# A change to a kernel

A Trainium2 kernel in raw Bass. Each change is traced through the code before it is run; then its result is given, and at the end why.

## The inputs

From the reference program:

~~~python
D_MODEL = 2048
BATCH = 1
SEQ = 256
DEPTH = 1
DEC_BATCH = 8
DEC_SEQ = 1
PAST_LEN = 2048
PAGE_SIZE = 128
NSA_HEADS = 16
NSA_KV_HEADS = 2
NSA_GROUP = NSA_HEADS // NSA_KV_HEADS
NSA_DH = 64
CMP_BLOCK = 32
CMP_STRIDE = 16
CMP_SPAN = CMP_BLOCK // CMP_STRIDE
CMP_HIDDEN = 64
SEL_BLOCK = 64
SEL_TOPK = 16
SEL_FORCE = 1.0e6
NSA_WINDOW = 512
DIL_PAIRS = ((128, 1), (512, 4), (2048, 16))
DIL_GROUPS = len(DIL_PAIRS)
DIL_HPG = 4
DIL_HEADS = DIL_GROUPS * DIL_HPG
DIL_DH = 128
ROPE_THETA = 500000.0
ROPE_FRACTION = 4
RMS_EPS = 1e-6
D_FF = ((8 * D_MODEL + 3 * 256 - 1) // (3 * 256)) * 256
Q_BLOCK = 128
NEG_INF = -1e30
NSA_Q_W = NSA_HEADS * NSA_DH
NSA_KV_W = 3 * 2 * NSA_KV_HEADS * NSA_DH
NSA_GATE_W = 3 * NSA_HEADS
DIL_QKV_W = 3 * DIL_HEADS * DIL_DH
MERGE_W = 2 * D_MODEL
PROJ_W = NSA_Q_W + NSA_KV_W + NSA_GATE_W + DIL_QKV_W + MERGE_W
DIL_OUT_W = DIL_HPG * DIL_DH
kernel_name = 'adaln_nsa_dilated_parallel_decoder_step'
~~~

The reference program's inputs, by name, type and shape:

~~~text
x_prompt: float32 [1, 256, 2048]
x_sample: float32 [8, 1, 2048]
cache_cmp_kv: float32 [1, 160, 128, 2, 2, 64]
cache_sel_kv: float32 [1, 160, 128, 2, 2, 64]
cache_win_kv: float32 [1, 8, 512, 2, 2, 64]
cache_dil1_kv: float32 [1, 8, 128, 2, 4, 128]
cache_dil2_kv: float32 [1, 8, 512, 2, 4, 128]
cache_dil3_kv: float32 [1, 8, 2048, 2, 4, 128]
page_table: int32 [8, 16]
c_prompt: float32 [1, 2048]
c_sample: float32 [8, 2048]
w_ada: float32 [1, 2048, 12288]
b_ada: float32 [1, 12288]
norm1_g: float32 [1, 2048]
w_in: float32 [1, 2048, 10544]
cmp_w1: float32 [1, 2, 32, 64, 64]
cmp_w2: float32 [1, 2, 64, 64]
cmp_pe: float32 [1, 2, 32, 64]
w_br_nsa: float32 [1, 1024, 2048]
w_br_dil: float32 [1, 512, 2048]
w_out: float32 [1, 2048, 2048]
norm2_g: float32 [1, 2048]
w_gate: float32 [1, 2048, 5632]
w_up: float32 [1, 2048, 5632]
w_down: float32 [1, 5632, 2048]
normf_g: float32 [2048]
~~~

## The kernel

This version passes the check below. Parts that the changes do not touch are left out, as marked.

~~~python
from contextlib import ExitStack
import numpy as np
import concourse.bass as bass
import concourse.mybir as mybir
from concourse.alu_op_type import AluOpType as ALU
F32 = mybir.dt.float32
F32R = mybir.dt.float32r
I32 = mybir.dt.int32
U32 = mybir.dt.uint32
ACT = mybir.ActivationFunctionType
AX = mybir.AxisListType
P = 128
# ... lines 13 to 15 left out
TP, B = 256, 8
# ... lines 17 to 28 left out
NG, HG, DD = 3, 4, 128
DHEADS = NG * HG
# ... lines 31 to 37 left out
CW = 256
SLOT = KT * CW
# ... lines 40 to 42 left out
CONST = {}
S0 = "newmask"
_c = 0
for _n, _w in (("ident", P), ("ones", P), ("part8", 8), ("cos_nsa", T), ("sin_nsa", T),
# ... lines 47 to 54 left out
CONST_A = CONST["cos_nsa"][0]
def constants():
# ... lines 57 to 61 left out
    put("ident", np.eye(P))
# ... lines 63 to 115 left out
class Signal:
    def __init__(self, sem, seen):
        self.sem, self.seen, self.marks, self.n = sem, seen, {}, 0
    def mark(self, *key, by=1):
        self.n += by
        if key:
            assert key not in self.marks, key
            self.marks[key] = self.n
        return self.sem, by
    def at(self, *key):
        if self.seen is None:
            return self.sem, 1
        return self.sem, self.seen[key]
# ... lines 129 to 146 left out
def program(nc, i_, o_, ctx, seen):
    signals = {}
    def sem(name):
        return ctx.enter_context(nc.semaphore(name))
# ... lines 151 to 153 left out
    WORDS = 53192
    mem_at = -(-nc.sbuf_base // 32) * 32
    mem = ctx.enter_context(nc.sbuf_tensor("mem", [P, WORDS], F32))
# ... lines 157 to 162 left out
    def part(words, at=None):
# ... lines 164 to 166 left out
        assert a + words <= WORDS, (a + words, WORDS)
        return mem[:, a:a + words]
# ... lines 169 to 174 left out
    ident, ones = const("ident"), const("ones")
# ... lines 176 to 179 left out
    xT0 = top[0]
# ... lines 181 to 189 left out
    ring0 = top[0]
    part(3 * SLOT)
    region = top[0]
    def slot(s, k=KT, n=CW):
        a = ring0 + s * SLOT if s < 3 else fourth
        return piece(a, SLOT, F32)[:, 0:k * n].rearrange("p (k n) -> p k n", n=n)
# ... lines 196 to 201 left out
    tmV0 = top[0]
    tmV = part(QT * DHEADS * P).rearrange("p (q j f) -> p q j f", q=QT, j=DHEADS)
    tmS = part(30 * P).rearrange("p (j f) -> p j f", f=P)
# ... lines 205 to 209 left out
    assert top[0] == CMP0 + 2 * 16 * 64
    w2 = part(2 * 64).rearrange("p (s e) -> p s e", e=64)
    peT = part(32)
    cmp_all = mem[:, CMP0:top[0]]
    assert top[0] == CMP0 + CMP_W
# ... lines 215 to 218 left out
    EW = 8 * P
    E = part(2 * EW).rearrange("p (u k) -> p u k", u=2)
    PT = [part(4 * P), tmp.rearrange("p j t -> p (j t)")[:, 4 * P:8 * P]]
    rt = mem[:, at0 + 1024:at0 + 1024 + 2 * T].rearrange("p (j t) -> p j t", t=T)
    stage = mem[:, at0:at0 + 1024].rearrange("p (u q f) -> p u q f", u=2, q=QT)
    ctop = at0
    cbsh = mem[:, ctop:ctop + 508]
    chid = mem[:, ctop + 508:ctop + 1016]
    cgl = mem[:, ctop + 1016:ctop + 1524]
    kTcP = mem[:, tmV0:tmV0 + 512].rearrange("p (j n) -> p j n", j=4)
    pbsh, phid, pgl = (mem[:, tmV0 + 512 + 64 * n:tmV0 + 576 + 64 * n].rearrange("p (j n) -> p j n", j=4) for n in range(3))
    pgv = mem[:, tmV0 + 704:tmV0 + 704 + 4 * NBP]
# ... lines 231 to 233 left out
    cmp_pt = mem[:, cos_at:cos_at + 8 * P].rearrange("p (q f) -> p q f", q=QT)
    class Zone:
        def __init__(self, a, words):
            self.a, self.end = a, a + words
        def take(self, words):
            a = self.a
            self.a += words
            assert self.a <= self.end, (self.a, self.end)
            return a
    def at(a, words):
        return mem[:, a:a + words]
    z_qk, z_dqk = Zone(qk0, (G + 3) * T), Zone(dqk0, 2 * DHEADS * T)
    z_tmn, z_tmv = Zone(dqk0 + 2 * DHEADS * T, QT * 6 * P), Zone(tmV0, QT * DHEADS * P)
    z_tmp, z_const, z_at = Zone(rstd0 + T, 4 * T), Zone(CONST_A, CONST["rowsel"][0] - CONST_A), Zone(at0, 2 * EW + 4 * P)
    slot3 = z_dqk.take(4096)
    c_sample = at(z_tmv.take(CONST["before"][0] - CONST_P), CONST["before"][0] - CONST_P)
    qb = at(z_tmv.take(B * 32), B * 32).rearrange("p (b r) -> p b r", r=32)
    qz = at(z_tmv.take(DHEADS * 64), DHEADS * 64).rearrange("p (j x) -> p j x", x=64)
    dqnew = at(z_tmv.take(96), 96).rearrange("p (j b) -> p j b", b=B)
    dknew = at(z_tmv.take(96), 96).rearrange("p (j b) -> p j b", b=B)
    knew = at(z_tmv.take(16), 16).rearrange("p (j b) -> p j b", b=B)
    pcmp, ptc = at(z_tmv.take(P), P), at(z_tmv.take(P), P)
    imp = at(z_tmv.take(4 * NSEL), 4 * NSEL)
    ranks = at(z_tmv.take(4 * NSEL), 4 * NSEL).rearrange("p (j i) -> p j i", i=NSEL)
    selx = at(z_tmv.take(P), P).rearrange("p (c j) -> p c j", c=4)
    am = at(z_tmv.take(P), P).rearrange("p (c j) -> p c j", c=4)
    gx = at(z_tmv.take(192), 192)
    gate12 = at(z_tmv.take(12), 12).rearrange("p (c r) -> p c r", r=3)
    stat_m, stat_d = (at(z_tmv.take(8), 8).rearrange("p (c r) -> p c r", r=2) for n in range(2))
    stat_n = at(z_tmv.take(2), 2)
    dstat = at(z_tmv.take(8), 8)
    st_m, st_w = (at(z_tmv.take(32), 32) for n in range(2))
    first = z_dqk.a
    before_c, rk = at(z_dqk.take(NSEL * NSEL), NSEL * NSEL), at(z_dqk.take(NSEL * NSEL), NSEL * NSEL).rearrange("p (j i) -> p j i", i=NSEL)
    z_dqk2 = Zone(first, z_dqk.end - first)
    win_at = [z_dqk2.take(1024), z_qk.take(1024), z_qk.take(1024)]
    win_k = [at(a, 512).rearrange("p (t f) -> p t f", t=4) for a in (win_at[0] + 512, win_at[2] + 512)]
# ... lines 271 to 288 stand in the diff
        a = g_slot(8 + 4 * kv + b // 2) + b % 2 * 1536 + g * 512
        return at(a, 512)
    def key_bank(y):
        return bank[(4, 5, 0)[y % 3]]
    def dil_bank(z):
# ... lines 294 to 296 left out
    prod = mem[:, region + KT * T:region + (KT + 4) * T].rearrange("p (j t) -> p j t", t=T)
    xs8 = gT[:, 0:B].unsqueeze(1)
    mT = mem[:, region:region + KT * T].rearrange("p (j t) -> p j t", t=T)
    fT = mem[:, region:region + FT * T].rearrange("p (j t) -> p j t", t=T)
    fourth = region + FT * T
    assert fourth + SLOT <= WORDS
    spare = fourth + SLOT
    dead_consts = CONST["cos_nsa"][0]
    def tiles_at(*runs):
        return [a + j * T for a, n in runs for j in range(n)]
    ffn_high = [spare + 2048, spare + 4096 + 4 * T, spare, dead_consts]
    h_high = tiles_at((oN0, 12), (spare + 4096, 4))
    siluP = part(KT * 32).rearrange("p (k c) -> p k c", c=32)
    ADA_PARTS, ADA_K = 6, 2
# ... lines 311 to 329 stand in the diff
    x_low = tiles_at((hT0, KT), (oN0, 12))
    m_low = tiles_at((region, KT))
    KD = FT // 4
    down_high = [spare, spare + KD * P, dead_consts, dead_consts + KD * P]
    F_EARLY = 6
    f_high = tiles_at((spare + 2 * KD * P, 4), (ffn_high[1] + 2048, 2), (hT0, 16), (oN0, 12), (spare + 2 * KD * P + 4 * T, 10))
    assert f_high[3] + T <= ffn_high[0] + 2048 <= h_high[12] and f_high[-1] + T <= f_high[4] and f_high[5] + T <= WORDS
    assert dead_consts + 2 * KD * P <= CONST_P + 96
# ... lines 338 to 341 left out
    def slot_at(s):
        return ring0 + s * SLOT if s < 3 else fourth
    c_rows = mem[:, region:region + D]
    c_sig = facA.rearrange("p j c -> p (j c)")
    x_tm = mem[:, region + 2 * D:region + 4 * D].rearrange("p (q f) -> p q f", q=QT)
# ... lines 347 to 353 stand in the diff
    KS0 = mem[:, fourth:fourth + 4096]
    first_pages = [mem[:, a:a + 4096] for a in (hT0, region, region + 4096)]
    def first_page(b):
        return first_pages[0 if b == 0 else 1 + (b - 1) % 2]
    kv_new = mem[:, spare:spare + 2 * B * P]
# ... lines 359 to 361 left out
    x_all = mem[:, xT0:xT0 + KT * T]
    pages = ctx.enter_context(nc.sbuf_tensor("pages", [P, B], I32))
    runs = ctx.enter_context(nc.sbuf_tensor("runs", [P, B], U32))
    bank = [ctx.enter_context(nc.psum_tensor(f"bank{n}", [P, 512], F32)) for n in range(8)]
    const_loaded = sem("const_loaded")
    pe_, act_, dve_ = signal("pe_step"), signal("act_step"), signal("dve_step")
# ... lines 368 to 371 left out
    slot_in = [signal(f"sample_slot{s}_in") for s in range(5)]
    slot_pages = [signal(f"sample_slot{s}_pages_in") for s in range(5)]
# ... lines 374 to 407 left out
    def chunk_low(n):
        return ring0 + n % 4 * 2048
    def chunk_high(n):
        return ring0 + (4 + n % 2) * 2048
# ... lines 412 to 419 left out
    TURNED = ("k", "v", "dk", "dv")
    def made(n):
        return dve_.at("roped", n) if TILES[n][0] in ROPED else act_.at("raw", n)
    LASTN = NT - 1
# ... lines 424 to 434 stand in the diff
        if kind == "n":
            return [((2 * kv + br) * W + kb * P, tmN[:, kb, 2 * (br + 1) + 1, kv * DH:(kv + 1) * DH])
                    for kv in range(KVH) for br in range(2) for kb in range(qt + 1)]
        return [(g * W + kb * P, tmV[:, kb, g * HG + h, :]) for g in range(NG) for kb in range(qt + 1)]
# ... lines 439 to 441 left out
    def _(sp):
# ... lines 443 to 447 left out
        def ada_load(a):
            part_, step = a // ADA_STEPS, a % ADA_STEPS
            sp.dma_start(ada_block(a),
                         w_ada[step * ADA_K * P:(step + 1) * ADA_K * P, part_ * D:(part_ + 1) * D].rearrange("(k p) n -> p k n", p=P))\
                .then_inc(*ada_in[ada_slot(a)].mark("w", a, by=16))
        for a in range(NA1):
# ... lines 454 to 457 left out
            if a >= 3:
                sp.wait_ge(*pe_.at("ada", a - 3))
            ada_load(a)
        for c, (col, n) in enumerate(CHUNKS):
            if c < 4:
                sp.wait_ge(*pe_.at("ada", NA1 - 3 if c < 2 else NA1 - 2))
            else:
                sp.wait_ge(*pe_.at("acc", c - 4))
            sp.dma_start(chunk_piece(chunk_low(c), c, F32), rows(w_in, slice(col, col + n))).then_inc(*proj_in[c % 4].mark("proj", c, by=16))
# ... lines 467 to 471 left out
            if c == 5:
                sp.wait_ge(x_stored, 16)
                sp.wait_ge(*dve_.at("hs", "n1", KT - 1))
                ada_load(NA1)
            if c - 4 in STEP_OF_TILE:
                a = STEP_OF_TILE[c - 4]
                sp.wait_ge(*pe_.at("ada", a))
                ada_load(a + 1)
# ... lines 480 to 486 stand in the diff
                sp.wait_ge(*dve_.at("sample_q"))
                before_at = CONST["before"][0]
                sp.dma_start(c_sample, i_["const"][:, CONST_P:before_at]).then_inc(sample_const, 16)
# ... lines 490 to 501 stand in the diff
            sp.dma_start(win_k[b % 2], rows_of_window[:, :, 0, :]).then_inc(*win_k_in[b % 2].mark("use", b, by=16))
# ... lines 503 to 511 stand in the diff
                sp.dma_start(slot(s), rows(w_in, bass.ds(col, CW))).then_inc(w_ld["merge"][s], 16)
            else:
                for kv in range(KVH):
# ... lines 515 to 523 stand in the diff
            sp.wait_ge(mg_half, i * 6 - 4)
            merge_load(0, cols[0])
            sp.wait_ge(mg_half, i * 6 - 2)
            merge_load(1, cols[1])
        for i in range(2):
# ... lines 529 to 555 left out
        for k in range(0, KT, 4):
# ... lines 557 to 559 left out
            sp.dma_start(o_["y_prompt"][0].rearrange("(q p) f -> p q f", p=P)[:, :, cols], y_tm[:, :, cols])\
                .then_inc(*outs_stored.mark(by=16))
        sp.dma_start(o_["y_sample"].rearrange("b o f -> (b o) f"), y_ts[0:B, :]).then_inc(*outs_stored.mark("y", by=16))
# ... lines 563 to 568 left out
    def _(pool):
        def first_gathers():
            for u in range(B):
# ... lines 572 to 574 left out
                    pool.wait_ge(*pe_.at(*{1: ("siluT",), 2: ("xT", KT - 1)}.get(u, ("used0", u - 2))))
                src = i_["cache_cmp_kv"][0].rearrange("n (j t) s h d -> (n j) (t s h d)", j=8)
                pool.indirect_dma_start(first_page(u), None, src, bass.IndirectOffsetOnAxis(runs[:, u:u + 1], 0))\
                    .then_inc(*pages_in[u % 3].mark("use", u, by=16))
        def selected_gathers():
# ... lines 580 to 592 stand in the diff
            a, z = src[c, 1:n].rearrange(f), dst[c, 0:n - 1].rearrange(f)
            a, z = a.rearrange("(q n) -> q n", q=16), z.rearrange("(q n) -> q n", q=16)
            w = a.shape[1] // parts
            return [(z[:, i * w:(i + 1) * w], a[:, i * w:(i + 1) * w]) for i in range(parts)]
        pool.wait_ge(*dve_.at("runs"))
        first_gathers()
        selected_gathers()
        for c in range(B):
            for z, a in copies("dil2", 512, c):
                pool.wait_ge(mg_half, 1 + 6 * c)
                pool.dma_start(z, a).then_inc(*caches_copied.mark(by=16))
        for c in range(B):
            pool.wait_ge(wo_half, 1 + 2 * c)
            for name, n in (("dil1", 128), ("win", WIN)):
                for z, a in copies(name, n, c):
                    pool.dma_start(z, a).then_inc(*caches_copied.mark(by=16))
        for c in range(B):
            for eighth, (z, a) in enumerate(copies("dil3", 2048, c, 8)):
# ... lines 611 to 615 left out
                pool.dma_start(z, a).then_inc(*caches_copied.mark(*(("all",) if (c, eighth) == (B - 1, 7) else ()), by=16))
    @block.tensor
    def _(pe):
        mm, turn = nc.tensor.matmul, nc.tensor.transpose
        pe.wait_ge(const_loaded, 16)
        pe.wait_ge(c_loaded, 2 * 16)
        for k in range(KT):
            last = turn(bank[0][:, 9 * k:9 * k + 9], c_rows[0:9, k * P:(k + 1) * P], ident[0:9, 0:9])
        last.then_inc(*pe_.mark("siluT"))
        pe.wait_ge(x_loaded, 2 * 16)
        for k in range(KT):
# ... lines 627 to 629 left out
            for q in range(QT):
                turn(z[:, q * P:(q + 1) * P], x_tm[:, q, k * P:(k + 1) * P], ident)
            turn(z[:, TP:T], x_ts[0:B, k * P:(k + 1) * P], ident[0:B, 0:B]).then_inc(*pe_.mark("xT", k))
        pe.wait_ge(vec_loaded, 4 * 16)
        turn(bank[1][:, 0:96], vec_rows[0:96, 0, :], ident[0:96, 0:96])
        turn(bank[1][:, 96:144], vec_rows[0:48, 1, :], ident[0:48, 0:48]).then_inc(*pe_.mark("vecT"))
# ... lines 636 to 649 left out
        def ada(a):
            part_, step = a // ADA_STEPS, a % ADA_STEPS
            if step == 0 and part_ in range(ADA_FIRST, ADA_LAST):
                pe.wait_ge(*dve_.at("mod", part_ - 1))
            elif step == 0 and part_ not in (0, ADA_LAST):
                pe.wait_ge(*act_.at("ada_row", part_ - 1))
            pe.wait_ge(*ada_in[ada_slot(a)].at("w", a))
            for k in range(ADA_K):
                for j in range(4):
                    last = mm(ada_banks(part_)[0][32 * j:32 * j + 32, :], siluP[:, step * ADA_K + k, :],
                              ada_block(a)[:, k, j * 512:(j + 1) * 512],
                              start=(step == k == 0), stop=(step == ADA_STEPS - 1 and k == ADA_K - 1))
            last.then_inc(*pe_.mark("ada", a))
        def ada_turn(part_):
            pe.wait_ge(*act_.at("ada_row", part_))
            if part_ not in (0, ADA_LAST):
                pe.wait_ge(*dve_.at("mod", part_ - 1))
            for f in range(4):
                last = turn(ada_banks(part_)[1][:, f * P:(f + 1) * P], ada_row(part_)[:, f * P:(f + 1) * P], ident)
            last.then_inc(*pe_.mark("ada_turn", part_))
        NX = 4 * B
        def sample_compress(x):
            if x < NX:
                b, kv, eighth = x // 4, x % 4 // 2, x % 2
                if x % 4 == 0:
                    pe.wait_ge(*pages_in[b % 3].at("use", b))
                page = first_page(b).rearrange("p (t f) -> p t f", f=CW)
                for half, e in enumerate((act_, dve_)):
                    if x >= 2:
                        pe.wait_ge(*e.at("cx", x - 2))
                    for t in range(4):
                        last = turn(bank[4 + 2 * (x % 2) + half][:, t * P:(t + 1) * P],
                                    page[:, 8 * eighth + 4 * half + t, kv * P:(kv + 1) * P], ident)
# ... lines 683 to 706 left out
        for x in range(NX + 2):
            if x in X_OF_STEP:
                ada(X_OF_STEP.index(x))
            sample_compress(x)
            if x in ROW_AT:
                ada_turn(ROW_AT[x])
# ... lines 713 to 715 left out
        def token_major(n):
# ... lines 717 to 721 left out
            for q in range(QT):
                turn(bank[6 + n % 2][:, q * P:(q + 1) * P], source(n)[:, q * P:(q + 1) * P], ident)
            turn(bank[6 + n % 2][0:B, TP:TP + P], source(n)[:, TP:T], ident).then_inc(*pe_.mark("tm", n))
        for n in range(NT + 2):
# ... lines 726 to 762 left out
            if n in STEP_OF_TILE:
                ada(STEP_OF_TILE[n])
            if n - 1 in ROW_OF_TILE:
                ada_turn(ROW_OF_TILE[n - 1])
            if n == 0:
                sample_kv(B - 1)
            if n == 1:
                pe.wait_ge(*act_.at("raw", 0))
                for q in range(QT):
                    turn(bank[6][:, q * 48:(q + 1) * 48], tmp[0:48, 0, q * P:(q + 1) * P], ident[0:48, 0:48])
                turn(bank[6][0:B, 128:176], tmp[0:48, 0, TP:T], ident[0:48, 0:48]).then_inc(*pe_.mark("gateT"))
# ... lines 774 to 782 left out
        def scores(u):
# ... lines 784 to 793 left out
            else:
                for g in range(NG):
# ... lines 796 to 798 left out
        def probs(u):
            pe.wait_ge(*dve_.at("p", u))
            if u >= 1:
                pe.wait_ge(*act_.at("pt", u - 1))
            for n, (c, _) in enumerate(blocks(u)):
                last = turn(bank[2 + n // 4][:, (n % 4) * P:(n % 4 + 1) * P], E[:, u % 2, c:c + P], ident)
            last.then_inc(*pe_.mark("pt", u))
        def pv(u):
            kind, qt, h = UNITS[u]
            pe.wait_ge(*act_.at("pt", u))
# ... lines 809 to 832 left out
        def cmp_turns(qt):
            pe.wait_ge(*(act_.at("cmp_pt", 0) if qt else dve_.at("cmp_p")))
            for g in range(G):
                last = mm(bank[7][g % 2 * DH:g % 2 * DH + 2 * NBP, g // 2 * P:(g // 2 + 1) * P],
                          cmp_p[:, qt, 2 * g:2 * g + 2, :].rearrange("p x n -> p (x n)"), ident, start=True, stop=True)
# ... lines 838 to 840 left out
        pe.wait_ge(*dve_.at("mod", ADA_LAST - 1))
        for u in range(NU + 2):
            if u < NU:
# ... lines 844 to 847 left out
            for a, at_unit in UNIT_OF_STEP.items():
                if at_unit == u:
                    ada(a)
# ... lines 851 to 854 left out
            if 1 <= u <= NU:
# ... lines 856 to 858 left out
            if u in TURN_AT:
                if TURN_AT[u] == ADA_LAST + 1:
                    pe.wait_ge(*dve_.at("am"))
                    pe.wait_ge(*act_.at("cpt"))
                ada_turn(TURN_AT[u])
            if u == 14:
# ... lines 865 to 867 left out
                pe.wait_ge(*dve_.at("mod", ADA_LAST))
# ... lines 869 to 877 left out
            if u == 17:
                pe.wait_ge(*dve_.at("cpg"))
                turn(bank[7][0:NBS, P:2 * P], pcmp[:, 0:NBS], ident).then_inc(*pe_.mark("cpt"))
# ... lines 881 to 884 left out
                    .then_inc(*pe_.mark("spread"))
        def copier(y):
            return (act_, dve_)[y % 5 % 2]
        def turn_keys(b):
# ... lines 889 to 895 stand in the diff
                    pe.wait_ge(*copier(y - 3).at("ky", y - 3))
                for t in range(4):
                    last = turn(key_bank(y)[:, t * P:(t + 1) * P],
                                page(b)[:, 4 * i + t, 0:P] if i < 4 else win_k[b % 2][:, t, :], ident)
                last.then_inc(*pe_.mark("ky", y))
        def key_scores(b):
            c, b2 = b // 2, b % 2
            if b2 == 0 and c:
                pe.wait_ge(*dve_.at("smask", c - 1))
            for g in range(4):
# ... lines 906 to 912 stand in the diff
                   start=(b2 == 0), stop=(b2 == 1 and g > 0))
            mm(bank[2][0:32, P:P + 2 * B], qb[:, b, :], knew.rearrange("p j b -> p (j b)"), start=False, stop=(b2 == 1))\
                .then_inc(*pe_.mark("ks", b))
        def pair_probs(c):
            pe.wait_ge(*act_.at("se", c))
            if c:
                pe.wait_ge(*act_.at("pt", "s", c - 1))
                pe.wait_ge(*dve_.at("pt", "s", c - 1))
# ... lines 921 to 929 stand in the diff
            pe.wait_ge(*dve_.at("pt", "s", c))
            if c:
                pe.wait_ge(*act_.at("oR", c - 1))
            for b in (2 * c, 2 * c + 1):
                pe.wait_ge(*win_v_in[b % 4].at("use", b))
                for r in range(2):
                    z = (b % 2 * 2 + r) * P
                    probs_ = PTs[c % 2][:, r * 4 * P:(4 - 3 * r) * P + r * 4 * P]
                    for t in range(4 if r == 0 else 1):
                        for g in range(4):
# ... lines 940 to 946 stand in the diff
        NZ = NG * B
        def dil_keys(z):
# ... lines 949 to 955 stand in the diff
                pe.wait_ge(*dve_.at("smask", 3))
            else:
                pe.wait_ge(*(act_, dve_)[(z - 3) % 2].at("kz", z - 3))
            for h in range(HG):
                last = turn(dil_bank(z)[:, h * P:(h + 1) * P], dil_rows(0, b, g)[:, h * P:(h + 1) * P], ident)
            last.then_inc(*pe_.mark("kz", z))
            if g == NG - 1 and b % 2:
                pe_.marks["used", w] = pe_.n
        def dil_scores(z):
            b, g = z // NG, z % NG
# ... lines 966 to 972 left out
        def dil_steps(z0, z1):
            for z in range(z0, z1):
                dil_keys(z)
                if z:
# ... lines 977 to 985 stand in the diff
            if b % 2 == 0 and b:
# ... lines 987 to 996 stand in the diff
        turn(bank[2][:, 2 * P:2 * P + 8], st_e[0:8, :], ident[0:8, 0:8]).then_inc(*pe_.mark("weights"))
        dil_steps(15, NZ)
        dil_scores(NZ - 1)
        for g in range(NG):
# ... lines 1001 to 1006 left out
        for b in range(B):
            out = bank[7][:, b * H:(b + 1) * H]
            for r in range(2):
                mm(out, oR[:, b // 2, b % 2, r, :], Sw[:, b // 2, b % 2, r, :], start=(r == 0), stop=False)
# ... lines 1011 to 1016 stand in the diff
        for g in range(NG):
            last = turn(bank[3][0:B, g * P:(g + 1) * P], Ed[:, 384 + g * B:384 + (g + 1) * B], ident)
        last.then_inc(*pe_.mark("dpt", 1))
        pe.wait_ge(*act_.at("PTd"))
# ... lines 1021 to 1027 stand in the diff
                              dil_rows(1, b, g)[:, h * P:(h + 1) * P], start=(g == 0), stop=(g == NG - 1))
            last.then_inc(*(pe_.mark("used", w) if b % 2 else pe_.mark()))
            if b % 4 == 3:
                pe_.marks["pvD", b // 4] = pe_.n
        pe.wait_ge(*dve_.at("PTd"))
        for g in range(NG):
            for h in range(HG):
                last = mm(bank[3][32 * h:32 * h + 32, 3 * P:4 * P], PTd[0:B, (NG + g) * P + 32 * h:(NG + g) * P + 32 * h + 32],
                          tmS[0:B, 6 + DHEADS + g * HG + h, :], start=(g == 0), stop=(g == NG - 1))
        last.then_inc(*pe_.mark("pvN"))
        heads = ident.rearrange("p (h r) -> p r h", r=RD)
# ... lines 1039 to 1056 left out
        def merge(i, first):
            for s in range(3):
                for f in range(2):
# ... lines 1060 to 1065 left out
                    elif not first and f == 0:
# ... lines 1067 to 1082 left out
        for i in range(2):
            for s in range(4):
                for f in range(2):
# ... lines 1086 to 1089 left out
                    elif n == 2:
# ... lines 1091 to 1145 left out
        for k in range(KT):
# ... lines 1147 to 1150 left out
            for q in range(QT):
                turn(z[:, q * P:(q + 1) * P], hT[:, k, q * P:(q + 1) * P], ident)
            turn(z[0:B, TP:TP + P], hT[:, k, TP:T], ident).then_inc(*pe_.mark("y", k))
# ... lines 1154 to 1163 left out
    def _(act):
# ... lines 1165 to 1180 left out
        def ada_out(part_):
            act.wait_ge(*pe_.at("ada", (part_ + 1) * ADA_STEPS - 1))
            if part_ >= 1:
                act.wait_ge(*pe_.at("ada_turn", part_ - 1))
            cp(ada_row(part_), ada_banks(part_)[0][:, :]).then_inc(*act_.mark("ada_row", part_))
# ... lines 1186 to 1189 left out
        def weights_high(n):
            if n < 2:
                act.wait_ge(*pe_.at("ada", NA1 - 1))
# ... lines 1193 to 1197 left out
        for x in range(NX + 3):
            if x in ROW_AT:
                ada_out(ROW_AT[x])
# ... lines 1201 to 1240 left out
        def tm(n):
# ... lines 1242 to 1249 left out
            elif kind == "dv":
# ... lines 1251 to 1257 left out
            cp(tmS[0:B, row, :], z[0:B, TP:TP + P]).then_inc(*act_.mark("tm", n))
            if kind == "dk" and j % 2:
# ... lines 1260 to 1262 left out
                if g == 0:
                    act.dma_start(o[:, 0, hh:hh + 2, :].rearrange("t h d -> t (h d)"), stage[:, u, 1, :])\
                        .then_inc(*stage_stored[u].mark(by=16))
                else:
                    act.dma_start(o[:, 0, hh:hh + 2, :].rearrange("(q p) h d -> p q (h d)", p=P), stage[:, u, :, :])\
                        .then_inc(*stage_stored[u].mark(*(("last",) if j >= DHEADS - 4 else ()), by=16))
            if kind == "v":
                act.wait_ge(*act_.last())
                name = ("cmp", "sel", "win")[j]
                act.dma_start(o_["p_" + name][0, 0].rearrange("(q p) s h d -> p q (s h d)", p=P),
                              tmN[:, :, 2 * j:2 * j + 2, :].rearrange("p q j f -> p q (j f)"))\
                    .then_inc(*(cmp_stored.mark("p_cmp", by=16) if j == 0 else rows_stored.mark(by=16)))
                dst = o_["s_" + name][0, :, 0] if j < 2 else o_["s_win"][0, :, WIN - 1]
                act.dma_start(dst.rearrange("b s h d -> b (s h d)"),
                              tmS[0:B, 2 * j:2 * j + 2, :].rearrange("p j f -> p (j f)")).then_inc(*rows_stored.mark(by=16))
            if kind == "dv" and j % HG == HG - 1:
# ... lines 1279 to 1281 left out
                if g == 0:
                    act.dma_start(o.rearrange("t h d -> t (h d)"), tmV[:, 1, 0:HG, :].rearrange("p j f -> p (j f)"))\
                        .then_inc(*rows_stored.mark(by=16))
                else:
                    act.dma_start(o.rearrange("(q p) h d -> p q (h d)", p=P),
                                  tmV[:, :, g * HG:(g + 1) * HG, :].rearrange("p q j f -> p q (j f)"))\
                        .then_inc(*rows_stored.mark(by=16))
                for kv in range(2):
                    r = 6 + kv * DHEADS + g * HG
                    act.dma_start(o_[f"s_dil{g + 1}"][0, :, DIL[g][0] - 1, kv].rearrange("b h d -> b (h d)"),
                                  tmS[0:B, r:r + HG, :].rearrange("p j f -> p (j f)"))\
                        .then_inc(*rows_stored.mark(*(("all",) if (g, kv) == (NG - 1, 1) else ()), by=16))
        for n in range(NT + 2):
            if n < NT:
# ... lines 1296 to 1298 left out
                if n >= 3:
# ... lines 1300 to 1302 left out
                    elif kind in ("v", "dv"):
# ... lines 1304 to 1310 left out
            if n in ROW_OF_TILE:
                ada_out(ROW_OF_TILE[n])
# ... lines 1313 to 1332 left out
        used = {}
        for n in range(NT):
            if TILES[n][0] in TURNED:
                act_.marks["tm_bank", n] = act_.marks[used.get(n % 2, ("gateS",))]
                used[n % 2] = ("tm", n)
        def pt_copy(u):
            act.wait_ge(*pe_.at("pt", u))
# ... lines 1340 to 1342 left out
            for c in range(0, tiles_, 4):
                w = min(4, tiles_ - c) * P
                cp(PT[c // 4][:, 0:w], bank[2 + c // 4][:, 0:w]).then_inc(*act_.mark(*(("pt", u) if c + 4 >= tiles_ else ())))
# ... lines 1346 to 1350 left out
        for u in range(NU + 2):
            if u - 1 in PART_END:
                ada_out(PART_END[u - 1])
            if u < NU:
# ... lines 1355 to 1369 left out
            if 1 <= u <= NU:
# ... lines 1371 to 1394 left out
        def exponentials(c):
            act.wait_ge(*dve_.at("snm", c))
            A(S[c % 2][:, 0:520], S[c % 2][:, 0:520], ACT.Exp, bias=stat_n[:, 0:1], scale=SC_N,
              accum_out=stat_d[:, c, 0:1]).then_inc(*act_.mark())
            A(S[c % 2][:, 520:656], S[c % 2][:, 520:656], ACT.Exp, bias=stat_n[:, 1:2], scale=SC_N,
              accum_out=stat_d[:, c, 1:2]).then_inc(*act_.mark("se", c))
        def probs_copy(c):
            act.wait_ge(*pe_.at("spt", c))
            if c >= 2:
                act.wait_ge(*pe_.at("used", 2 * c - 3))
            cp(PTs[c % 2][:, 0:4 * P], bank[6][:, :]).then_inc(*act_.mark("pt", "s", c))
        def values_copy(c):
            act.wait_ge(*pe_.at("used", 2 * c + 1))
# ... lines 1408 to 1412 left out
        act.wait_ge(*pe_.at("pv", NU - 1))
        for b in range(B):
            keys_copy(b, 0)
            keys_copy(b, 2)
            if b % 2 == 0 and b:
                exponentials(b // 2 - 1)
            keys_copy(b, 4)
            if b % 2 == 0 and b:
# ... lines 1421 to 1426 stand in the diff
                probs_copy(3)
            if z == 10:
                values_copy(3)
            if z == 12:
                act.wait_ge(*dve_.at("stats"))
                A(st_e[0:8, :], st_e[0:8, :], ACT.Exp, scale=SC_N).then_inc(*act_.mark("weights"))
# ... lines 1433 to 1443 left out
        def high(a, buffer, f, k_tiles, done):
            raw = piece(a, SLOT, F32)[:, 0:k_tiles * CW].rearrange("p (k n) -> p k n", n=CW)[:, :, f * P:(f + 1) * P]
# ... lines 1446 to 1492 left out
        for n in range(16):
# ... lines 1494 to 1498 left out
            elif n:
# ... lines 1500 to 1572 left out
    def _(dve):
# ... lines 1574 to 1586 left out
        for k in range(KT + 3):
# ... lines 1588 to 1594 left out
            elif k > 4:
# ... lines 1596 to 1604 left out
        def ada_mod(part_):
            j16 = slice(part_ * KT, (part_ + 1) * KT)
            dve.wait_ge(*pe_.at("ada_turn", part_))
            v.tensor_tensor(modT[:, j16, :].rearrange("p (j f) c -> p j f c", f=4),
                            ada_banks(part_)[1][:, :].rearrange("p (f j c) -> p j f c", f=4, j=4)[:, :, :, 0:9],
                            biasT[:, j16].rearrange("p (j f) -> p j f", f=4).unsqueeze(3).broadcast_to([P, 4, 4, 9]), ALU.add)\
                .then_inc(*dve_.mark("mod", part_))
# ... lines 1612 to 1634 left out
        for x in range(NX + 3):
            if x - 2 in ROW_AT:
                ada_mod(ROW_AT[x - 2])
# ... lines 1638 to 1662 left out
        def norm(tag, g, shift):
# ... lines 1664 to 1666 left out
            elif tag == "n2":
# ... lines 1668 to 1689 left out
        for n in range(NT):
            kind, j = TILES[n]
            if n - 1 in ROW_OF_TILE:
                ada_mod(ROW_OF_TILE[n - 1])
# ... lines 1694 to 1803 left out
                link(v.tensor_tensor(rk[0:H], rk[0:H], const("before")[0:H].rearrange("p (j i) -> p j i", i=NSEL), ALU.mult))
# ... lines 1805 to 1841 left out
        for u in range(NU):
# ... lines 1843 to 1850 left out
            if u >= 2:
                dve.wait_ge(*pe_.at("pt", u - 2))
# ... lines 1853 to 1883 left out
                link(v.reciprocal(den[:, 0:1], den[:, 0:1]))
                v.tensor_scalar(e[:, 0:3 * W], e[:, 0:3 * W], den[:, 0:1], None, ALU.mult).then_inc(*dve_.mark("p", u))
            if u - 1 in TURN_AT:
                ada_mod(TURN_AT[u - 1])
# ... lines 1888 to 1894 stand in the diff
            if c >= 2:
                dve.wait_ge(*pe_.at("spw", c - 2))
            v.memset(s_[:, 512:528], NEG).then_inc(*dve_.mark())
            mask = am[:, c, :].unsqueeze(1).unsqueeze(3).broadcast_to([P, 4, 32, 4])
# ... lines 1899 to 1903 left out
            v.tensor_copy(s_[:, 528:656], bank[2][:, 0:P]).then_inc(*dve_.mark("swin", c))
# ... lines 1905 to 1913 left out
            if y >= 7:
                dve.wait_ge(*pe_.at("ks", (y - 7) // 5))
            v.tensor_copy(key_buffer(y), key_bank(y)[:, :]).then_inc(*dve_.mark("ky", y))
        def probs_copy(c):
# ... lines 1918 to 1925 stand in the diff
            v.tensor_copy(key_buffer(40 + z), dil_bank(z)[:, :]).then_inc(*dve_.mark("kz", z))
        dve.wait_ge(*pe_.at("pv", NU - 1))
        for b in range(B):
            keys_copy(b, 1)
            keys_copy(b, 3)
            if b % 2 == 0 and b:
                probs_copy(b // 2 - 1)
            if b % 2:
                softmax(b // 2)
# ... lines 1935 to 1940 stand in the diff
                                st_m[0:8].unsqueeze(1).broadcast_to([8, 4, 32]), ALU.subtract).then_inc(*dve_.mark("stats"))
            if z == 13:
                dve.wait_ge(*act_.at("weights"))
                part_sums = S[1][0:8, 0:P]
                link(v.tensor_tensor(part_sums, st_e[0:8, :], bank[2][0:8, P:2 * P], ALU.mult))
                link(v.tensor_reduce(st_w[0:8, :], part_sums.rearrange("p (g c) -> p c g", g=4), AX.X, ALU.add))
                link(v.reciprocal(st_w[0:8, :], st_w[0:8, :]))
                v.tensor_tensor(st_e[0:8].rearrange("p (g c) -> p g c", g=4), st_e[0:8].rearrange("p (g c) -> p g c", g=4),
# ... lines 1949 to 1957 left out
        v.tensor_tensor(Ed[:, 384:408].rearrange("p (g k) -> p g k", g=NG), bank[0][:, 384:408].rearrange("p (g k) -> p g k", g=NG),
                        const("new_dil").unsqueeze(1).broadcast_to([P, NG, B]), ALU.add).then_inc(*dve_.mark())
# ... lines 1960 to 1972 left out
        def low(a, buffer, f, k_tiles, done):
            raw = piece(a, SLOT, F32)[:, 0:k_tiles * CW].rearrange("p (k n) -> p k n", n=CW)[:, :, f * P:(f + 1) * P]
# ... lines 1975 to 2131 left out
        def down(i, u, before, kept_before=True, very_first=False):
# ... lines 2133 to 2158 left out
def kernel(**inputs):
# ... lines 2160 to 2162 left out
    for _ in range(2):
# ... lines 2164 to 2166 left out
        ins["const"] = nc.dram_tensor("in_const", (P, CONST_W), F32, kind="ExternalInput").ap()
# ... lines 2168 to 2178 left out
~~~

## The check

Each version is built for the chip and then run in the instruction-level simulator with its race detector on. The run must end, and the outputs must be finite and agree with the reference within bounds. A version can fail by a data race, a semaphore race, a deadlock, NaN or inf, wrong values, a read of memory that it has not written, or a refusal by the build. The simulator fills memory that was never written with NaN and refuses most reads of bytes that still belong to an earlier tile. The race detector takes semaphore waits and drains, with what follows from them, as order. Queue order serves between TensorE's matmuls and transposes, except in the row-tile case below; on another engine it does not order a compute instruction's write after an earlier compute instruction's read, whatever the distance. It also counts as data races, when nothing orders them, two engines on one PSUM bank and 32-partition quadrant, reads included; two matmuls from different row tiles of one tiling mode into one bank and quadrant; and two Pool instructions in which different Q7 cores both read or both write the same 16 partitions, the cores being counted from each operand's start partition. A wait on an engine's compute instruction covers its earlier compute instructions. Most reads of SBUF or PSUM bytes last written under another tensor's name are refused, padding included.

## Change 1, to the kernel above

~~~diff
--- before.py
+++ after.py
@@ -271,18 +271,19 @@
     win_v = [at(a, 512).rearrange("p (t f) -> p t f", t=4) for a in (win_at[0], win_at[1], win_at[1] + 512, win_at[2])]
     SW = 656
     S = [at(z_qk.take(SW), SW), at(z_const.take(SW), SW)]
-    PTW = 4 * P + P + 2 * P
-    PTs = [at(z_const.take(PTW), PTW) for n in range(2)]
+    PTs = [at(z_const.take(w), w) for w in (6 * P, 5 * P + 64)]
+    last_row = at(z_const.take(512), 512)
     Sw = at(z_at.take(256), 256).rearrange("p (c u r h) -> p c u r h", c=4, u=2, r=2)
     oR = at(z_at.take(2048), 2048).rearrange("p (c u r f) -> p c u r f", c=4, u=2, r=2)
-    st_e = at(z_const.take(P), P)
+    st_e = at(z_at.take(P), P)
     KSB = [z_tmp.take(512) for n in range(2)] + [z_tmn.take(512) for n in range(3)] + [z_dqk2.take(512) for n in range(2)]
     kcS, vcS = (at(CMP0 + n * B * P, B * P).rearrange("p (b n) -> p b n", n=P) for n in range(2))
     Ed, PTd = S[0][:, 0:408], PTs[0][:, 0:6 * P]
     oRd = [at(KSB[2], 1024).rearrange("p (b f) -> p b f", f=P), at(KSB[0], P)]
-    USES = 16
+    SLOT_OF = [0, 3, 1, 2] * 2 + [0, 3, 4, 1, 2, 0, 3, 4]
+    USE_BEFORE = {8: 4, 9: 5, 11: 6, 12: 7, 13: 8, 14: 9, 15: 10}
     def g_slot(w):
-        return (slot3, ring0, ring0 + SLOT, ring0 + 2 * SLOT, xT0)[w % 5]
+        return (slot3, ring0, ring0 + SLOT, ring0 + 2 * SLOT, xT0)[SLOT_OF[w]]
     def page(b):
         return at(g_slot(b), SLOT).rearrange("p (t f) -> p t f", f=CW)
     def dil_rows(kv, b, g):
@@ -311,19 +312,19 @@
     ADA_STEPS = KT // ADA_K
     NA = ADA_PARTS * ADA_STEPS
     ADA_FIRST, ADA_LAST = 2, 3
-    NA1, NA2 = ADA_FIRST * ADA_STEPS, ADA_LAST * ADA_STEPS
+    NA1, NA2, NA3 = ADA_FIRST * ADA_STEPS, ADA_LAST * ADA_STEPS, (ADA_PARTS - 1) * ADA_STEPS
     X_OF_STEP = [a * 5 // 4 for a in range(NA1)]
     ROW_AT = {X_OF_STEP[(p + 1) * ADA_STEPS - 1] + 1: p for p in range(ADA_FIRST)}
     TILE_OF_STEP = {NA1 + i: 5 + i * 4 for i in range(NA2 - NA1)}
     STEP_OF_TILE = {n: a for a, n in TILE_OF_STEP.items()}
     ROW_OF_TILE = {TILE_OF_STEP[(p + 1) * ADA_STEPS - 1] + 1: p for p in range(ADA_FIRST, ADA_LAST)}
     def ada_slot(a):
-        return (a + 2) % 3 if a < NA1 else 3 if a < NA2 else (a - NA2 + 3) % 4
+        return (a + 2) % 3 if a < NA1 else 3 if a < NA2 or a >= NA3 else (a - NA2 + 3) % 4
     def ada_block(a):
         at_ = (ring0, ring0 + SLOT, ring0 + 2 * SLOT, xT0)[ada_slot(a)]
         return piece(at_, SLOT, F32)[:, :].rearrange("p (k n) -> p k n", n=D)
     def ada_banks(part_):
-        return (bank[3], bank[1]) if part_ < ADA_FIRST else (bank[1], bank[1]) if part_ < ADA_LAST else (bank[6], bank[7])
+        return (bank[3], bank[1]) if part_ < ADA_FIRST else (bank[1], bank[1]) if part_ < ADA_LAST else (bank[6], bank[7]) if part_ < ADA_PARTS - 1 else (bank[3], bank[3])
     merge_high, wout_high = ffn_high[0:3], ffn_high[3:] + ffn_high[0:3]
     late = region + (KT + 4) * T
     x_high = tiles_at((late + 7 * T, 8), (late + 19 * T, 5), (spare + 4096, 3), (late, 7), (late + 15 * T, 4), (spare + 4096 + 3 * T, 1))
@@ -347,7 +348,7 @@
     x_ts = mem[:, region + 4 * D:region + 5 * D]
     vec_rows = mem[:, region + 5 * D:region + 5 * D + 2 * P].rearrange("p (u f) -> p u f", u=2)
     assert region + 5 * D + 512 <= fourth
-    rows_of_tiles = {ADA_FIRST: mem[:, tmV0 + 1024:tmV0 + 1536]}
+    rows_of_tiles = {ADA_FIRST: mem[:, tmV0 + 1024:tmV0 + 1536], ADA_PARTS - 1: last_row}
     def ada_row(part_):
         return rows_of_tiles.get(part_, tmp.rearrange("p j t -> p (j t)")[:, 0:512])
     y_tm, y_ts = x_tm, x_ts
@@ -424,11 +425,11 @@
     UNITS = [("d", qt, h) for h in range(HG) for qt in range(QT)] + [("n", qt, g) for g in range(G) for qt in range(QT)]
     ND = HG * QT
     NU = len(UNITS)
-    NF = NA - NA2
-    UNIT_OF_STEP = {NA2 + i: i if i < 2 else i - 1 for i in range(NF)}
-    PART_END = {UNIT_OF_STEP[(p + 1) * ADA_STEPS - 1]: p for p in range(ADA_LAST, ADA_PARTS)}
-    TURN_AT = {10: ADA_LAST, 21: ADA_LAST + 1, NU + 1: ADA_LAST + 2}
-    assert NF == 3 * ADA_STEPS and max(PART_END) == NU - 2
+    NF = NA3 - NA2
+    UNIT_OF_STEP = {NA2 + i: i * 11 // 8 for i in range(NF)}
+    PART_END = {UNIT_OF_STEP[(p + 1) * ADA_STEPS - 1]: p for p in range(ADA_LAST, ADA_PARTS - 1)}
+    TURN_AT = {12: ADA_LAST, 22: ADA_LAST + 1}
+    assert NF == 2 * ADA_STEPS and max(PART_END) < 22 and NA - NA3 == B
     def blocks(u):
         kind, qt, h = UNITS[u]
         W = P * (qt + 1)
@@ -480,7 +481,7 @@
         for a in range(NA2 + 1, NA2 + 4):
             sp.wait_ge(*pe_.at("acc", NT - 2 if a == NA2 + 1 else NT - 1))
             ada_load(a)
-        for a in range(NA2 + 4, NA):
+        for a in range(NA2 + 4, NA3 + 1):
             sp.wait_ge(*pe_.at("ada", a - 4))
             ada_load(a)
             if a == NA2 + 13:
@@ -490,12 +491,12 @@
                 sp.dma_start(before_c, i_["const"][:, before_at:CONST_W]).then_inc(order_loaded, 16)
         def dil_load(w):
             kv, q = (w - 8) // 4, w % 4
-            sp.wait_ge(*pe_.at("used", w - 5))
+            sp.wait_ge(*(pe_.at("used", USE_BEFORE[w]) if w in USE_BEFORE else pe_.at("ada", NA - 1)))
             for b in (2 * q, 2 * q + 1):
                 for g, (_, d) in enumerate(DIL):
                     src = i_[f"cache_dil{g + 1}_kv"][0, b].rearrange("(n r) s h d -> n r s (h d)", r=d)[:, 0, kv]
                     sp.dma_start(dil_rows(kv, b, g), src)\
-                        .then_inc(*slot_in[w % 5].mark(*(("use", w) if (b % 2, g) == (1, NG - 1) else ()), by=16))
+                        .then_inc(*slot_in[SLOT_OF[w]].mark(*(("use", w) if (b % 2, g) == (1, NG - 1) else ()), by=16))
         for b in range(B):
             rows_of_window = i_["cache_win_kv"][0, b].rearrange("(p t) s h d -> p t s (h d)", t=4)
             sp.wait_ge(*(dve_.at("am") if b == 0 else pe_.at("s", NU - 1) if b == 1 else pe_.at("ky", 5 * b - 6)))
@@ -503,9 +504,10 @@
             if b >= 4:
                 sp.wait_ge(*pe_.at("win_used", b - 4))
             sp.dma_start(win_v[b % 4], rows_of_window[:, :, 1, :]).then_inc(*win_v_in[b % 4].mark("use", b, by=16))
-            if b >= 6:
-                dil_load(b + 2)
-        for w in range(B + 2, USES):
+            if b:
+                sp.wait_ge(*pe_.at("ada", NA3 + b - 1))
+                ada_load(NA3 + b)
+        for w in (8, 9, 10, 13, 11, 12, 14, 15):
             dil_load(w)
         def merge_load(s, col):
             if s < 2:
@@ -515,9 +517,9 @@
                     sp.dma_start(slot(2)[kv * DH:(kv + 1) * DH, 0:8, :], head_rows(kv, slice(0, CW))).then_inc(w_ld["merge"][2], 16)
                 sp.dma_start(slot(2)[:, 8:12, :], rows(w_bd, slice(0, CW))).then_inc(w_ld["merge"][2], 16)
         for s in range(3):
-            sp.wait_ge(*pe_.at("used", 11 + s))
+            sp.wait_ge(*pe_.at("used", (11, 12, 14)[s]))
             merge_load(s, (C_MERGE, C_MERGE + D, 0)[s])
-        sp.wait_ge(*pe_.at("used", 14))
+        sp.wait_ge(*pe_.at("used", 15))
         sp.dma_start(x_all, x_kept).then_inc(x_back, 16)
         with sp.Fori(1, 8) as i:
             cols = [sp.snap(i * CW + C_MERGE), sp.snap(i * CW + (C_MERGE + D))]
@@ -580,13 +582,13 @@
             for w in range(B):
                 if w == 0:
                     pool.wait_ge(*dve_.at("sample_q"))
-                elif w < 5:
-                    pool.wait_ge(*pe_.at("ada", NA - 4 + w % 4))
+                elif w < 4:
+                    pool.wait_ge(*pe_.at("ada", NA3 - (1, 3, 2)[w - 1]))
                 else:
-                    pool.wait_ge(*pe_.at("used", w - 5))
+                    pool.wait_ge(*pe_.at("used", w - 4))
                 src = i_["cache_sel_kv"][0].rearrange("n (j t) s h d -> (n j) (t s h d)", j=8)
                 pool.indirect_dma_start(at(g_slot(w), SLOT), None, src, bass.IndirectOffsetOnAxis(runs[:, w:w + 1], 0))\
-                    .then_inc(*slot_pages[w % 5].mark("use", w, by=16))
+                    .then_inc(*slot_pages[SLOT_OF[w]].mark("use", w, by=16))
         def copies(name, n, c, parts=1):
             src, dst = i_[f"cache_{name}_kv"][0], o_[f"s_{name}"][0]
             f = "t s h d -> (t s h d)"
@@ -889,7 +891,7 @@
             for i in range(5):
                 y = 5 * b + i
                 if i == 0:
-                    pe.wait_ge(*slot_pages[b % 5].at("use", b))
+                    pe.wait_ge(*slot_pages[SLOT_OF[b]].at("use", b))
                 if i == 4:
                     pe.wait_ge(*win_k_in[b % 2].at("use", b))
                 if y >= 3:
@@ -906,7 +908,7 @@
                 pe.wait_ge(*copier(5 * b + g).at("ky", 5 * b + g))
                 mm(bank[1][32 * g:32 * g + 32, :], qb[:, b, :], key_buffer(5 * b + g), start=(b2 == 0), stop=(b2 == 1))
             if b2 == 0 and c:
-                pe.wait_ge(*dve_.at("swin", c - 1))
+                pe.wait_ge(*dve_.at("pt", "s", c - 1))
             pe.wait_ge(*act_.at("ky", 5 * b + 4))
             for g in range(4):
                 mm(bank[2][32 * g:32 * g + 32, 0:P], qb[:, b, :], key_buffer(5 * b + 4)[:, g * P:(g + 1) * P],
@@ -921,9 +923,9 @@
             for t in range(4):
                 last = turn(bank[6][:, t * P:(t + 1) * P], S[c % 2][:, t * P:(t + 1) * P], ident)
             last.then_inc(*pe_.mark("spt", c))
-            turn(bank[3][:, 0:P], S[c % 2][:, 528:656], ident)
+            turn(bank[2][:, 144:272], S[c % 2][:, 528:656], ident)
             for r in range(2):
-                last = turn(bank[3][0:B, (1 + r) * P:(2 + r) * P], S[c % 2][:, 512 + r * B:520 + r * B], ident)
+                last = turn(bank[2][0:B, 272 + 32 * r:304 + 32 * r], S[c % 2][0:32, 512 + r * B:520 + r * B], ident[0:32, 0:32])
             last.then_inc(*pe_.mark("spw", c))
         def pair_values(c):
             pe.wait_ge(*act_.at("pt", "s", c))
@@ -940,7 +942,7 @@
                             values = page(b)[:, 4 * g + t, P:2 * P] if r == 0 else win_v[b % 4][:, g, :]
                             mm(bank[7][32 * g:32 * g + 32, z:z + P], probs_[:, t * P + 32 * g:t * P + 32 * g + 32], values,
                                start=(t == 0), stop=(g > 0 and t == 3 - 3 * r))
-                    last = mm(bank[7][0:32, z:z + P], PTs[c % 2][0:B, (5 + r) * P:(5 + r) * P + 32], tmS[0:B, 2 * (r + 1) + 1, :],
+                    last = mm(bank[7][0:32, z:z + P], PTs[c % 2][0:B, 5 * P + 32 * r:5 * P + 32 * r + 32], tmS[0:B, 2 * (r + 1) + 1, :],
                               start=False, stop=True)
                 last.then_inc(*pe_.mark("used", b))
                 pe_.marks["win_used", b] = pe_.n
@@ -949,7 +951,7 @@
             b, g = z // NG, z % NG
             w = 8 + b // 2
             if g == 0 and b % 2 == 0:
-                pe.wait_ge(*slot_in[w % 5].at("use", w))
+                pe.wait_ge(*slot_in[SLOT_OF[w]].at("use", w))
             if z < 2:
                 pe.wait_ge(*copier(37 + 2 * z).at("ky", 37 + 2 * z))
             elif z == 2:
@@ -977,9 +979,10 @@
                     dil_scores(z - 1)
         pe.wait_ge(*act_.at("o", NU - 1))
         pe.wait_ge(*dve_.at("max", NU - 1))
-        pe.wait_ge(*dve_.at("mod", ADA_PARTS - 1))
+        pe.wait_ge(*dve_.at("mod", ADA_PARTS - 2))
         for b in range(B):
             turn_keys(b)
+            ada(NA3 + b)
             if b % 2 == 0 and b:
                 pair_probs(b // 2 - 1)
             key_scores(b)
@@ -987,10 +990,11 @@
                 pair_values(b // 2 - 1)
         dil_steps(0, 6)
         pair_probs(3)
-        pe.wait_ge(*dve_.at("swin", 3))
+        ada_turn(ADA_PARTS - 1)
+        dil_steps(6, 9)
+        pe.wait_ge(*dve_.at("pt", "s", 3))
         turn(bank[2][0:8, 0:P], stat_m.rearrange("p c r -> p (c r)"), ident)
         turn(bank[2][0:8, P:2 * P], stat_d.rearrange("p c r -> p (c r)"), ident).then_inc(*pe_.mark("stats"))
-        dil_steps(6, 9)
         pair_values(3)
         dil_steps(9, 15)
         pe.wait_ge(*dve_.at("weights_t"))
@@ -1011,6 +1015,7 @@
             last = mm(out, vcS[0:NBS, b, :], ptc[0:NBS, b * H:(b + 1) * H], start=False, stop=True)
         last.then_inc(*pe_.mark("oT"))
         pe.wait_ge(*dve_.at("dp"))
+        pe.wait_ge(*dve_.at("mod", ADA_PARTS - 1))
         for g in range(NG):
             last = turn(bank[6][:, g * P:(g + 1) * P], Ed[:, g * P:(g + 1) * P], ident)
         last.then_inc(*pe_.mark("dpt", 0))
@@ -1021,7 +1026,7 @@
         for b in range(B):
             w = 12 + b // 2
             if b % 2 == 0:
-                pe.wait_ge(*slot_in[w % 5].at("use", w))
+                pe.wait_ge(*slot_in[SLOT_OF[w]].at("use", w))
             for g in range(NG):
                 for h in range(HG):
                     last = mm(bank[1 + b // 4][32 * h:32 * h + 32, b % 4 * P:(b % 4 + 1) * P], PTd[:, g * P + 32 * h:g * P + 32 * h + 32],
@@ -1421,6 +1426,8 @@
                 probs_copy(b // 2 - 1)
                 values_copy(b // 2 - 1)
         for z in range(0, NG * B, 2):
+            if z == 2:
+                ada_out(ADA_PARTS - 1)
             if z == 4:
                 exponentials(3)
             if z == 6:
@@ -1888,7 +1895,6 @@
             if u < ND:
                 compressed(u)
             select(u)
-        ada_mod(ADA_PARTS - 1)
         def softmax(c):
             s_ = S[c % 2]
             dve.wait_ge(*pe_.at("ks", 2 * c + 1))
@@ -1918,8 +1924,8 @@
             dve.wait_ge(*pe_.at("spw", c))
             if c >= 2:
                 dve.wait_ge(*pe_.at("used", 2 * c - 3))
-            v.tensor_copy(PTs[c % 2][:, 4 * P:5 * P], bank[3][:, 0:P]).then_inc(*dve_.mark())
-            v.tensor_copy(PTs[c % 2][0:B, 5 * P:7 * P], bank[3][0:B, P:3 * P]).then_inc(*dve_.mark("pt", "s", c))
+            v.tensor_copy(PTs[c % 2][:, 4 * P:5 * P], bank[2][:, 144:272]).then_inc(*dve_.mark())
+            v.tensor_copy(PTs[c % 2][0:B, 5 * P:5 * P + 64], bank[2][0:B, 272:336]).then_inc(*dve_.mark("pt", "s", c))
         def dil_copy(z):
             dve.wait_ge(*pe_.at("kz", z))
             dve.wait_ge(*(pe_.at("ks", B - 1) if z < 7 else pe_.at("sz", z - 7)))
@@ -1935,6 +1941,8 @@
         for z in range(1, NG * B, 2):
             if z == 7:
                 probs_copy(3)
+                ada_mod(ADA_PARTS - 1)
+            if z == 9:
                 dve.wait_ge(*pe_.at("stats"))
                 link(v.tensor_reduce(st_m[0:8, :], bank[2][0:8, 0:P].rearrange("p (g c) -> p c g", g=4), AX.X, ALU.max))
                 v.tensor_tensor(st_e[0:8].rearrange("p (g c) -> p g c", g=4), bank[2][0:8, 0:P].rearrange("p (g c) -> p g c", g=4),
~~~

### Trace

1. Hunks in order.
- Layout: `PTs` become 768 and 704 words; `last_row` (512) joins `z_const`; `st_e` moves to `z_at`; `SLOT_OF` and `USE_BEFORE` replace `w % 5`.
- Ada: `NA3` is added; part 5 takes slot 3 (xT0), bank 3 and `last_row`.
- Units: `UNIT_OF_STEP`, `PART_END`, `TURN_AT` are respaced.
- SP: the ada load range, `dil_load` waits and order, ada loads in the window loop, merge and x_all waits.
- Pool: gather waits, `slot_pages` index.
- PE: spw transposes move from bank 3 to bank 2; `ada(NA3 + b)` per b; `ada_turn(5)` after `pair_probs(3)`; stats move behind `dil_steps(6, 9)`; a "mod" wait precedes dpt 0.
- ACT: `ada_out(5)` at z = 2. DVE: `ada_mod(5)` at z = 7, stats at z = 9, probs_copy reads bank 2.

2. Space. `z_at` holds 2*1024+512 = 2560 words; 256+2048+128 = 2432 fits. `z_const` use goes from 656+1792+128 = 2576 to 656+768+704+512 = 2640, 64 words more. The width up to "rowsel" is left out, so the sum cannot be formed. `PTd` needs 6*P = 768, exactly `PTs[0]`. The deepest PTs read ends at 5*P+64 = 704, exactly `PTs[1]`.

3. Slots by hand. `SLOT_OF` is 0,3,1,2,0,3,1,2,0,3,4,1,2,0,3,4. Prior tenants: w=8 follows 4, 9 follows 5, 11 follows 6, 12 follows 7, 13 follows 8, 14 follows 9, 15 follows 10. These are the `USE_BEFORE` entries. w=10 opens xT0 after `pe_.at("ada", NA - 1)`. Gathers 4..7 wait on `w - 4`, the same slot. Correct.

4. First gathers against ada blocks. ADA_STEPS = 8, so NA2 = 24, NA3 = 40, NA = 48. Slots `(a - NA2 + 3) % 4`: 36→3, 37→0, 38→1, 39→2. Gather 1 lands in ring0+2*SLOT (ada slot 2) and waits on NA3-1 = 39; gather 2 in ring0, waits 37; gather 3 in ring0+SLOT, waits 38. Load 40 into xT0 waits on ada 36, its last reader. Loads 41..47 each wait on the preceding step. All tenants are covered.

5. Does the SP order stall? b = 4: win_k waits ky 14, win_v waits win_used 0 (PE `pair_values(0)` at b = 2), load 44 waits ada 43 (PE at b = 3). b = 7: win_used 3 comes at PE b = 4, and load 47 waits ada 46 at b = 6. Then 8 and 9 wait on used 4, 5 (PE b = 6), 10 on ada 47, 13 on used 8 (z = 5, inside `dil_steps(0, 6)`), 11 and 12 on used 6, 7 (`pair_values(3)`). PE needs only w = 8 and 9 before `pair_values(3)`, since z 6..8 is b = 2; w = 10 for z = 12 is already issued. 14 waits used 9 (z = 11), 15 used 10 (z = 17). No cycle.

6. Semaphores. slot_in[0] serves 8 then 13; 13 is issued only after used 8, thus after PE passed its wait for 8. Pairs 9/14 and 10/15 are alike. The Trainium skill warns that two DMAs in flight on one semaphore can mislead an intermediate wait. Within one w the six loads share it, but PE waits for the last load's total, and no later load on that semaphore is then in flight.

7. Merge loads into slots 0, 1, 2: ring0's last tenant is w=11, ring0+SLOT's is 12, ring0+2*SLOT's is 14, as in `(11, 12, 14)[s]`. x_all waits used 15, xT0's last tenant.

8. Bank 2, with two matters now in one bank. Scores use columns 0:144; spw uses 144:272 and 272:336. Could a transpose clear an open group's bits? Per the Trainium skill, a `first_mm` clears bits over the whole bank in the quadrants written. `pair_probs(c-1)` runs before `key_scores(2c)`, whose first matmul has start; `key_scores(2c+1)` follows with no transpose to bank 2 between. `pair_probs(3)` follows `key_scores(7)`. Groups stay whole.

9. Bank 2 across engines. PE writes spw after `act_.at("se", c)`, and `exponentials` waits snm; softmax's printed bank 2 copy is "swin". The snm mark lies in left-out lines after it, where its name and the required order agree. DVE reads the spw output after "spw"; PE's next writes wait `dve_.at("pt", "s", c - 1)` in `key_scores`, or `"pt", "s", 3` before stats. At b = 2 DVE does keys_copy 1 and 3, then probs_copy(0), which waits only on spw 0, already issued. That is no deadlock.

10. Transpose shapes: input S[0:32, 8 columns], identity 32x32, output [8, 32] in partitions 0:8. Row tile starts at 0, as for the 128-row transposes, so there is no pair of different row tiles. Readers take `5 * P + 32 * r` with 32 columns, rows 0:B, just what DVE copies. Rows beyond 32 were never consumed.

11. Bank 3 as ada's accumulator. Before b = 0, PE waits `act_.at("o", NU - 1)`, later on ACT than the unit's PT copy. `dil_bank` is left out; its waits (ky 37, ky 39, smask 3) fit banks 5, 4, 1. ACT copies bank 3 after ada 47; `ada_turn(5)` overwrites after `ada_row` 5; DVE reads it; dpt 1 in bank 3 follows the new `dve_.at("mod", ADA_PARTS - 1)`. Lines 1001 to 1006 are unseen.

12. `last_row`: ACT writes at z = 2 before PE reads; ACT has by then followed DVE's softmax and PE's ada 47, so unit-phase readers of those constants are behind it. `st_e`: first written by DVE at z = 9, over PT[0] words whose reads ended with pv NU-1.

13. Tail order. ACT: z=2 ada_out(5), z=4 exponentials(3), z=6 probs_copy(3). PE's `dil_scores(4)` needs kz 4, after exponentials(3), which needs snm 3. DVE z=7 waits spw 3 and ada_turn 5, both issued before `dil_steps(6, 9)`, whose `dil_scores(7)` needs kz 7. Stats are issued next; DVE z=9 waits them; ACT z=12 and DVE z=13 follow. No loop.

14. Units: steps fall at 0,1,2,4,5,6,8,9 and 11,12,13,15,16,17,19,20; PART_END is 9 and 20. Row 3 is copied at ACT u=10, turned at 12, added at DVE 13; PE u=14 waits mod 3, reachable. Part 4's first step at 11 waits row 3. Row 4 is copied at 21, turned at 22, added at 23 < NU.

15. Could the constant load be late? SP reaches a = 37 only after ada 33, now unit 12, formerly 8. Should DVE need `c_sample` before about unit 12, PE and DVE would block each other. Printed uses hint at later: PE takes "cpg" at u = 17. The DVE wait is left out.

16. siluP and biasT are now read later. siluP comes from its own `part`; bytes of the printed sample zones come from other allocations. biasT's place is unseen.

17. Forecast: no printed line breaks. The riskiest access is spw in bank 2, closed by the `"pt", "s", c - 1` wait. Residual risks are the unseen `z_const` limit and the `c_sample` timing. A pass is expected.

Verdict before the run: it passes the check (chance of passing: 75 in 100).

### Result

The version passed the check. It also gave the right result on a Trainium2 chip.

## Why change 1 passed

A near version failed with a data race:

~~~text
PsumBankConflict: PSUM bank conflict (core 0): DVE READ(bank2) and the earlier PE WRITE(bank2) both use PSUM bank 2, partitions 0-31, and nothing orders them: the earlier instruction is PE instruction #3965 and engine DVE is only synchronized with PE instructions through #3956.
Prior Instruction I-5304 :  PE Matmult out=[dt.float32@bank2_set+128:[[512, 32], [1, 16]]] in=[dt.float32@mem_set+41882:[[53192, 128], [1, 16]], dt.float32@mem_set+40730:[[53192, 128], [1, 32]]] start_tensor_calc=False stop_tensor_calc=False tile_size=(128, 32) tile_position=(0, 0)  update:S[pe_step]++1
[cut]
~~~

From that version to this one:

~~~diff
--- before.py
+++ after.py
@@ -909,5 +909,5 @@
                 mm(bank[1][32 * g:32 * g + 32, :], qb[:, b, :], key_buffer(5 * b + g), start=(b2 == 0), stop=(b2 == 1))
             if b2 == 0 and c:
-                pe.wait_ge(*dve_.at("swin", c - 1))
+                pe.wait_ge(*dve_.at("pt", "s", c - 1))
             pe.wait_ge(*act_.at("ky", 5 * b + 4))
             for g in range(4):
~~~

The easiest place to break was bank 2. The change moves the probability transposes from bank 3 to `bank[2]` columns 144:336, beside the scores in columns 0:144. DVE's `probs_copy` now reads bank 2 while PE could already be writing the next pair's scores there. Disjoint columns do not help. The Trainium skill's PSUM page makes bank and 32-partition quadrant the unit of collision, and the message applies the same rule.

`pe.wait_ge(*dve_.at("pt", "s", c - 1))` keeps it right. That mark sits on `probs_copy`'s second copy, so it covers the first copy, and also the earlier "swin" copy whose wait it replaces.

The near version kept `"swin", c - 1`, which DVE marks before it reads the transposes. The blamed write, bank 2 at offset 128 with 16 columns and stop False, is the `knew` matmul of an even `b`. DVE was synchronized through #3956. The four matmuls to bank 1, four to bank 2 and the `knew` one make nine, which gives #3965; so #3956 is likely the "spw" transpose. The DVE read is likely one of `probs_copy`'s two copies, since the message names only its bank and partitions. The near version on a chip: not run.

The trace in hindsight. Step 9 decided it: it names the `"pt", "s", c - 1` wait as the order between DVE's reads and PE's next bank 2 writes, and step 17 picks the same line as the riskiest point. Step 9 does not say that the dropped "swin" wait is covered too, though the later DVE mark covers it. The recounted slots, ada steps, units (NU = 24) and `z_const` sum of 2640 hold.

Steps 2, 9, 11, 15 and 16 lean on left-out lines: the end of `z_const`, the "snm" mark, `dil_bank` with lines 1001 to 1006, the first `c_sample` wait, and `biasT`'s place. The pass settles these for the simulator, and the correct chip run agrees.

To carry over. When transposes move into a PSUM bank that another group still uses, check that the next write to any column of that bank and quadrant waits for the last read of the moved data, not only for the bank's old reader.
